# A change to a kernel

A Trainium2 kernel in Tile. Each change is traced through the code before it is run; then its result is given, and at the end why.

## The inputs

From the reference program:

~~~python
D_MODEL = 1024
BATCH = 1
SEQ = 256
DEPTH = 2
CHUNK = 64
N_A_LAYERS = DEPTH // 2
N_B_LAYERS = DEPTH - N_A_LAYERS
A_HEADS = 8
A_KEY_DIM = 128
A_VAL_DIM = D_MODEL // A_HEADS
A_FORGET_DIM = A_HEADS * A_KEY_DIM
A_IN_DIM = 2 * A_FORGET_DIM + 2 * D_MODEL
B_HEADS = 16
B_HEAD_DIM = D_MODEL // B_HEADS
B_DIM = B_HEADS * B_HEAD_DIM
B_PAST_CHUNKS = 8
B_BAND = (B_PAST_CHUNKS + 1) * CHUNK
REL_CLIP = 256
N_REL = REL_CLIP + CHUNK
FFN_DIM = -(-8 * D_MODEL // (3 * 256)) * 256
NORM_EPS = 1e-6
N_MOD = 6
MASK_VALUE = -1e30
MIN_FORGET = 1e-30
DEPTH_2 = 1
MEM_LEN = 256
EPS = 1e-6
HEAD_DIM = 64
ATTN_WIDTH = D_MODEL // 2
ATTN_Q_HEADS = ATTN_WIDTH // HEAD_DIM
ATTN_KV_HEADS = 2
ATTN_REP = ATTN_Q_HEADS // ATTN_KV_HEADS
KV_WIDTH = ATTN_KV_HEADS * HEAD_DIM
WINDOW = 128
ATTN_BLOCK = 128
SGU_WIDTH = D_MODEL - ATTN_WIDTH
SGU_GROUP_DIM = 64
SGU_GROUPS = SGU_WIDTH // SGU_GROUP_DIM
SGU_CHUNK = 128
IN_WIDTH = ATTN_WIDTH + 2 * KV_WIDTH + 2 * SGU_WIDTH
X_HEADS = 4
def setup_inputs(seed=0):
    out = dict(first_inputs(seed))
    for name, value in second_inputs(seed + 1).items():
        if name != "x":
            out[name + "_2"] = value
    return out
def setup_inputs(seed=0):
    import zlib
    import numpy as np
    out = dict(_drawn_inputs(seed))
    spreads = {}
    factors = {'norm_mix': 2.833,
     'a_out_norm': 3.177,
     'kv_norm': 8.0,
     'q_norm_2': 2.971,
     'attn_sinks_2': 3.686,
     'sgu_norm_2': 5.084,
     'norm_cross_2': 8.0,
     'norm_mem_2': 6.437,
     'cq_norm_2': 8.0,
     'ck_norm_2': 8.0,
     'norm_ffn_2': 8.0}
    for name, (base, spread) in spreads.items():
        noise = np.random.default_rng([zlib.crc32(name.encode()), seed]).standard_normal(out[name].shape)
        drawn = base * np.exp(spread * noise) if base else spread * noise
        out[name] = __import__('jax').numpy.asarray(drawn.astype(out[name].dtype))
    for name, factor in factors.items():
        out[name] = (out[name] * factor).astype(out[name].dtype)
    return out
~~~

## The kernel

This version passes the check below. Parts that the changes do not touch are left out, as marked.

~~~python
from collections import deque
from contextlib import ExitStack
from functools import partial
from itertools import chain, islice
import numpy as np
import concourse.bass as bass
import concourse.tile as tile
from concourse import mybir
from concourse.bass import ds
from concourse.masks import make_identity
F32 = mybir.dt.float32
F32R = mybir.dt.float32r
# ... lines 13 to 18 left out
PSUM = bass.MemoryType.PSUM
DRAM = bass.MemoryType.DRAM
P = 128
D = 1024
T = 256
KC = D // P
FFN = 2816
EPS = 1e-6
NEG = -1e30
NE = 32
# ... lines 29 to 34 stand in the diff
XB = 2
TB = 3
RL = 8
RA = 0.75
SEQ = ("rss", "srs", "srrs", "srs")
CAP = 64
COLS = {}
_n = 0
for _name, _w in [("nm0", 8), ("nf0", 8), ("nm1", 8), ("nf1", 8), ("kvn", 8), ("lb", 8), ("modb", 112),
# ... lines 44 to 68 left out
    before = i < j
# ... lines 70 to 76 left out
for _name, _w in [("masks", 192), ("before", 128), ("upto", 128), ("win", 256), ("iota", 257), ("two", 128)]:
    KOFF[_name] = (_n, _w)
    _n += _w
def build(tc, A, out, dbg=None):
    with ExitStack() as ctx:
        _build(ctx, tc, tc.nc, A, out, dbg or {})
def _build(ctx, tc, nc, A, out, dbg):
    cp = ctx.enter_context(tc.tile_pool(name="const", bufs=1))
# ... lines 85 to 91 stand in the diff
    gp = dense.enter_context(tc.tile_pool(name="dense", bufs=1))
    side = ctx.enter_context(ExitStack())
    sp = side.enter_context(tc.tile_pool(name="side", bufs=1, side="right"))
    def tap(name, ap):
        if name in dbg:
            nc.sync.dma_start(dbg[name], ap)
    h = cp.tile([P, KC, T], F32, name="h")
    crow = sp.tile([P, D], F32, tag="mt", name="crow", bufs=2)[0:1]
    nc.sync.dma_start(crow, A["rows"][:, ROWS["c"][0]:ROWS["c"][0] + D])
    for i in range(4):
        nc.sync.dma_start(h[:, 2 * i:2 * i + 2, :], A["xT"][i * 256:i * 256 + 256].rearrange("(k p) t -> p k t", p=P))
    cols = cp.tile([P, NCOL], F32, name="cols")
    nc.sync.dma_start(cols, A["cols"])
# ... lines 105 to 121 left out
    def kconst(pool, name):
        o, w = KOFF[name]
        t = pool.tile([P, w], F32, name="k_" + name)
        nc.sync.dma_start(t, A["consts"][:, o:o + w])
        return t
    def row(pool, name):
        o, w = ROWS[name]
        t = pool.tile([P, w], F32, name="row_" + name)
        src = A["rows"]
# ... lines 131 to 134 left out
    def uid(s):
        ctr[0] += 1
        return f"{s}{ctr[0]}"
# ... lines 138 to 143 left out
    def wtile(src, k=KC, n=512):
        src = src if isinstance(src, list) else [src]
        m = 2048 // n
        chunks = []
        for i in range(0, k, m):
            t = wslot(n)
            c = min(m, k - i)
            o = 0
            for x in src:
                wd = x.shape[-1]
                nc.sync.dma_start(t[:, :c, o:o + wd], x[i * P:(i + c) * P].rearrange("(k p) n -> p k n", p=P))
                o += wd
            chunks += [t[:, j, :] for j in range(c)]
        return chunks
    def split(raw, w=512, keep=lambda i: i):
        hi = gp.tile([P, w], F32R, tag="whi", name=uid("whi"), bufs=4)
        lo = gp.tile([P, w], F32R, tag="wlo", name=uid("wlo"), bufs=4)
        keep(nc.scalar.activation(hi, raw, AF.Copy))
        keep(nc.vector.tensor_sub(lo, raw, hi.bitcast(F32)))
        return hi, lo
    def mm3(o, lh, ll, rh, rl, first, last):
# ... lines 165 to 173 stand in the diff
    def pause(n):
        late.extend([lambda: None] * n)
    def flush():
        while late:
            late.popleft()()
    def tick():
        if late:
            late.popleft()()
        rate[1] += rate[0]
        while rate[1] >= 1 and rows_:
            rate[1] -= 1
            rows_.popleft()[1]()
        if not rows_:
            rate[1] = 0
    def steps_t(w, u, ps, n=512, ks=range(KC)):
        for i, k in enumerate(ks):
            hi, lo = split(w[k], n)
            for j in range(n // P):
                s = slice(j * P, (j + 1) * P)
                mm3(ps[j // 2][:, j % 2, :], hi[:, s], lo[:, s], u[0][:, k, :], u[1][:, k, :],
                    i == 0 and j % 2 == 0, i == KC - 1)
            tick()
            yield
    def steps_n(w, u, ps, n=512):
        for k in range(KC):
# ... lines 199 to 202 left out
            tick()
            yield
    def gemm_t(w, u, n=512, pool=None, ks=range(KC)):
        ps = [bank(pool) for _ in range(n // 256)]
        for _ in steps_t(w, u, ps, n, ks):
            pass
        return ps
    def flat2(pool=None):
        return [bank(pool).rearrange("p a b -> p (a b)") for _ in range(2)]
    def gemm_n(w, u, n=512, pool=None):
        ps = flat2(pool)
        for _ in steps_n(w, u, ps, n):
            pass
# ... lines 216 to 220 left out
    def inv_rms(ss, n, w=T, eps=0, pool=None):
        r, v, t = ((pool or tp_[0]).tile([P, w], F32, tag=f"rms_{x}{w}", name=uid(x), bufs=2 if x == "r" else 1) for x in "rvt")
        nc.scalar.activation(r, ss, AF.Ln, scale=1.0 / n, bias=epsc[:, eps:eps + 1])
        nc.scalar.activation(r, r, AF.Exp, scale=-0.5)
        nc.scalar.activation(v, ss, AF.Identity, scale=1.0 / n, bias=epsc[:, eps:eps + 1])
# ... lines 226 to 233 left out
    def sum_squares(src, scale=None, pool=pm, tag="mm"):
        ss = pool.tile([P, T], F32, tag=tag, name=uid("ss"))
        for kk in range(4):
            sq = tp_[0].tile([P, 2, T], F32, tag="sq", name=uid("sq"), bufs=2)
            if scale is None:
# ... lines 239 to 249 left out
    def put_u(u, k, src, gain, r, shift=None, keep=lambda i: i):
# ... lines 251 to 253 left out
        if shift is None:
            nc.scalar.activation(hi, t, AF.Copy)
            nc.vector.tensor_sub(lo, t, hi.bitcast(F32))
        else:
            keep(nc.scalar.activation(hi, t, AF.Identity, bias=shift))
# ... lines 259 to 272 left out
    for i in range(2):
        ps = bank(pa).rearrange("p a b -> p (a b)")
# ... lines 275 to 280 left out
    def mod_queue(g, gain=None):
        def one(j):
            w = sp.tile([P, D], F32, tag="mt", name=uid("mt"), bufs=2)
            nc.sync.dma_start(w, A["modT"][g, j * P:(j + 1) * P, :])
# ... lines 285 to 289 left out
    def mod_need(g):
        while any(x == g for x, _ in rows_):
            rows_.popleft()[1]()
    def mod_bias(g):
        o, _ = COLS["modb"]
        return cols[:, o + g * 8:o + g * 8 + 8]
    def mod_done(g, gain=None):
        nc.vector.tensor_add(modc[:, g, :], modr[:, g, :], mod_bias(g))
        if gain is not None:
            nc.vector.scalar_tensor_tensor(modc[:, g, :], modc[:, g, :], 1.0, colblk(gain), op0=ALU.add, op1=ALU.mult)
    def mcol(g):
        return lambda k: modc[:, g, k:k + 1]
    def residual(kk, ps, gate=None):
        if gate is None:
            nc.vector.tensor_add(hpair(kk), ps, hpair(kk))
        else:
            for k2 in range(2):
                k = 2 * kk + k2
                nc.vector.scalar_tensor_tensor(h[:, k, :], ps[:, k2, :], gate(k), h[:, k, :], op0=ALU.mult, op1=ALU.add)
    def out_proj(name, u, gate=None, done=None):
        for half in range(2):
            ps = gemm_t(wtile(A[name][:, half * 512:(half + 1) * 512]), u, pool=pa)
            for i in range(2):
                residual(2 * half + i, ps[i], gate)
            if done:
                done(half)
# ... lines 316 to 323 left out
    def mem_prepare():
        m = []
        for i in range(2):
            m.append(sp.tile([P, 4, T], F32, tag="mt", name=uid("mt"), bufs=2))
            nc.sync.dma_start(m[i], A["memT"][i * 512:i * 512 + 512].rearrange("(k p) t -> p k t", p=P))
        r = inv_rms(sum_squares(lambda kk: m[kk // 2][:, 2 * (kk % 2):2 * (kk % 2) + 2, :], None, pb, "bg"), D)
        for k in range(KC):
            late.append(partial(put_u, um, k, m[k // 4][:, k % 4, :], col("nmem", k), r))
    def mem_weight(name, c, pool=pb):
        w = sp.tile([P, KC, T], F32, tag="fw", name=uid("fw"))
# ... lines 334 to 345 stand in the diff
        for c in range(2):
            nc.tensor.matmul(ss, ones, sq[:, c * T:(c + 1) * T], start=c == 0, stop=c == 1)
        r = inv_rms(ss, 256)
        for c in range(2):
            nc.vector.scalar_tensor_tensor(e[:, c, :], e[:, c, :], col("ckn", c), r, op0=ALU.mult, op1=ALU.mult)
        nc.sync.dma_start(memk_d[:, 2 * hd:2 * hd + 2, :], e)
    def mem_v(c, pool=pb):
        w, ps, e = mem_weight("w_cv", c, pool)
# ... lines 354 to 366 left out
    ss = pm.tile([P, T], F32, tag="mm", name=uid("ss"))
# ... lines 368 to 373 left out
    fps = [[bank(pa) for _ in range(2)] for _ in range(2)]
    qps = [[bank(), bank()], [bank(), bank(pb)]]
# ... lines 376 to 378 left out
    parts = deque()
    def u_row(k):
        wm = wslot(D)
        for g in range(2):
            nc.sync.dma_start(wm[:, g, :], A["modT"][g, k * P:k * P + P, :])
        ws[k] = wslot(2048)
        nc.sync.dma_start(ws[k][:, 0, :], A["a_w_in"][k * P:k * P + P, 0:2048])
        one = slice(k, k + 1)
        mod_row(wm[:, 0, :], 0, k, keep)
        yield
        mod_row(wm[:, 1, :], 1, k, keep)
        yield
        keep(nc.scalar.activation(modc[:, 0, one], modr[:, 0, one], AF.Identity, bias=mod_bias(0)[:, one]))
        keep(nc.scalar.activation(modc[:, 1, one], modr[:, 1, one], AF.Identity, scale=col("nm0", k), bias=gb[:, one]))
        yield
        t = gp.tile([P, T], F32, tag="ut", name=uid("ut"), bufs=2)
        keep(nc.vector.scalar_tensor_tensor(t, h[:, k, :], mcol(1)(k), r, op0=ALU.mult, op1=ALU.mult))
        keep(nc.scalar.activation(u[0][:, k, :], t, AF.Identity, bias=mcol(0)(k)))
        yield
        keep(nc.vector.scalar_tensor_tensor(u[1][:, k, :], t, mcol(0)(k), u[0][:, k, :].bitcast(F32), op0=ALU.add, op1=ALU.subtract))
        yield
    def w_split(n):
# ... lines 401 to 405 left out
        yield
        keep(nc.vector.tensor_sub(lo, raw, hi.bitcast(F32)))
        yield
    for _ in chain(islice(row_ := u_row(0), 3), w_split(0), row_, w_split(1), w_split(2)):
        pass
    for n in range(4 * KC):
# ... lines 412 to 415 left out
        for c in SEQ[b]:
            next(row_ if c == "r" else sp_, None)
        hi, lo = parts.popleft()
        ps = (fps + qps)[n % 4]
# ... lines 420 to 422 left out
    with tc.tile_pool(name="hgrn", bufs=1, reuse_waits="tile") as hp:
# ... lines 424 to 443 left out
        def a_in(c):
            return wtile(A["a_w_in"][:, c * 512:(c + 1) * 512])
# ... lines 446 to 451 left out
        def f_head(hd, fast):
            if fast:
                nc.vector.tensor_scalar(kd[:, hd, :], f[:, hd, :], nomlb[:, hd:hd + 1], omlb[:, hd:hd + 1], op0=ALU.mult, op1=ALU.add)
            else:
                nc.scalar.activation(kd[:, hd, :], f[:, hd, :], AF.Identity, scale=nomlb[:, hd:hd + 1], bias=omlb[:, hd:hd + 1])
            nc.vector.tensor_scalar(f[:, hd, :], f[:, hd, :], omlb[:, hd:hd + 1], lb[:, hd:hd + 1], op0=ALU.mult, op1=ALU.add)
# ... lines 458 to 476 left out
        def blocks(hf):
            for j in range(4):
                for tt in range(2):
                    for bl in range(4):
                        yield j, tt, bl, 4 * hf + j, slice(tt * P + bl * 32, tt * P + bl * 32 + 32)
        def level(lv, hf):
            ah = at[:, 4 * hf:4 * hf + 4]
            if lv == 1:
                ps = bank().rearrange("p a (b c) -> p (a b) c", c=64)
                ps = ps.rearrange("p n (two c) -> p n two c", two=2)
                for j, tt, bl, hd, t in blocks(hf):
                    nc.tensor.matmul(ps[bl * 32:bl * 32 + 32, 2 * j + tt, :, :], kd[:, hd, t], qx[:, :, hd, t],
# ... lines 489 to 491 left out
            elif lv <= 16:
                ps = pm.tile([P, 8, 32], F32, tag="mm", name=uid("lv"))
                for j, tt, bl, hd, t in blocks(hf):
                    nc.tensor.matmul(ps[bl * 32:bl * 32 + 32, 2 * j + tt, :], kd[:, hd, t], qx[:, 1, hd, t],
# ... lines 496 to 502 left out
            elif lv == 32:
                ps = pm.tile([P, 4, 2, 32], F32, tag="mm", name=uid("l32"))
# ... lines 505 to 512 left out
            elif lv == 64:
                ps = pm.tile([P, 4, 2, 64], F32, tag="mm", name=uid("l64"))
# ... lines 515 to 519 left out
            else:
                ps = pm.tile([P, 4, P], F32, tag="mm", name=uid("l128"))
# ... lines 522 to 525 left out
        def v_steps(c):
            ps = flat2(pa)
            yield from steps_n(a_in(c), u, ps)
            for tt in range(2):
                nc.scalar.activation(v[:, tt, (c - 4) * 512:(c - 4) * 512 + 512], ps[tt], AF.Copy)
        def g_steps(c):
            ps = flat2(pa)
            yield from steps_n(a_in(c), u, ps)
# ... lines 534 to 536 left out
        fill = chain(v_steps(4), v_steps(5), g_steps(6), g_steps(7))
        for hf in range(2):
            for i in range(2):
                f_out(hf, i, fps[hf])
        next(fill)
        for hf in range(2):
# ... lines 543 to 545 left out
            next(fill)
            for i in range(2):
                q_out(hf, i, qps[hf])
            next(fill)
        for lv in (1, 2, 4, 8, 16, 32, 64, 128):
# ... lines 551 to 554 left out
            for hf in range(2):
# ... lines 556 to 558 left out
                next(fill, None)
                next(fill, None)
        for _ in fill:
            pass
        rate[0] = 0.75
        tap("v", v)
        table()
        oT = new_u()
        for hf in range(2):
# ... lines 568 to 574 stand in the diff
                    vs = slice(hd * P, hd * P + P)
                    nc.tensor.matmul(po[:, j, :], at[:, hd, tt, :], v[:, 0, vs], start=True, stop=tt == 0)
                    if tt == 1:
                        nc.tensor.matmul(po[:, j, :], at[:, hd, 2, :], v[:, 1, vs], start=False, stop=True)
                    sq = hp.tile([P, P], F32, tag="osq", name=uid("osq"), bufs=2)
                    nc.scalar.activation(sq, po[:, j, :], AF.Square, accum_out=ss[:, 4 * tt + j:4 * tt + j + 1])
            r = inv_rms(ss, P, 8, pool=gs)
            for tt in range(2):
                t = hp.tile([P, 4, P], F32, tag="ot", name=uid("ot"), bufs=2)
                for j in range(4):
                    hd = 4 * hf + j
                    nc.vector.scalar_tensor_tensor(t[:, j, :], pos[tt][:, j, :], r[:, 4 * tt + j:4 * tt + j + 1],
                                                   g[:, tt, hd * P:hd * P + P], op0=ALU.mult, op1=ALU.mult)
                tp = pm.tile([P, 4, P], F32, tag="mm", name=uid("tp"))
# ... lines 589 to 591 left out
                nc.scalar.activation(oT[0][o], tp, AF.Copy, scale=col("aon"))
                nc.vector.scalar_tensor_tensor(oT[1][o], tp, col("aon"), oT[0][o].bitcast(F32), op0=ALU.mult, op1=ALU.subtract)
        mem_v(0)
        mod_need(2)
        out_proj("a_w_out", oT, mcol(2))
    mod_need(4)
    tap("hm0", h)
    def ffn(layer, shift, scale, gate, filler):
        u = new_u()
        norm([(mcol(scale), mcol(shift), u)])
        filler()
        win, wout = A["ffn_w_in"][layer], A["ffn_w_out"][layer]
        with tc.tile_pool(name=f"ffn{layer}", bufs=2, reuse_waits="tile") as fp, \
                tc.tile_pool(name=f"fw{layer}", bufs=6, reuse_waits="tile") as fw:
            slots[:] = [fw] * 6 + [wp] * 6
            wcount[0] = 0
            acc = [bank(pa) for _ in range(4)]
            def second(bk, wo, hh, hl):
                for f2, half in ((0, 0), (1, 0), (0, 1), (1, 1)) if bk == 10 else ((0, 0), (0, 1), (1, 0), (1, 1)):
                        fc = bk * 2 + f2
                        hi, lo = split(wo[(bk % 2) * 2 + f2][:, half * 512:half * 512 + 512])
                        for j in range(4):
                            sl = slice(j * P, j * P + P)
                            mm3(acc[2 * half + j // 2][:, j % 2, :], hi[:, sl], lo[:, sl], hh[:, f2, :], hl[:, f2, :],
                                fc == 0 and j % 2 == 0, fc == 21)
                        tick()
            prev = None
            for bk in range(11):
                w = wtile([win[:, bk * 256:bk * 256 + 256], win[:, FFN + bk * 256:FFN + bk * 256 + 256]])
                if bk % 2 == 0:
                    nf = 4 if bk < 10 else 2
                    wo = wtile(wout[bk * 256:bk * 256 + nf * P, :], nf, D)
                ps = gemm_t(w, u)
                if prev is not None:
# ... lines 626 to 632 left out
                prev = (bk, wo, hh, hl)
# ... lines 634 to 636 left out
            for kk in range(4):
                residual(kk, acc[kk], mcol(gate))
# ... lines 639 to 645 left out
    def probabilities(ps, s, nk, nmax, sums, j):
        nc.scalar.activation(s[:, :nk], s[:, :nk], AF.Exp, bias=nmax[:, j:j + 1], accum_out=sums[:, j:j + 1])
    with tc.tile_pool(name="band", bufs=1, reuse_waits="tile") as bp:
# ... lines 649 to 651 left out
        for k in range(KC):
            put_u(u, k, h[:, k, :], mcol(13)(k), r, mcol(12)(k))
            pause(1 if k else 6)
            late.append(partial(put_u, u1, k, h[:, k, :], mcol(7)(k), r, mcol(6)(k)))
# ... lines 656 to 659 left out
        kT = bp.tile([P, 8, T], F32, name="kT")
        qz = bp.tile([P, 16, T], F32, name="qz")
        v = bp.tile([P, 2, D], F32, name="v1")
        nc.gpsimd.memset(qz[64:128, 0::2, :], 0.0)
        nc.gpsimd.memset(qz[0:64, 1::2, :], 0.0)
        def k_out(c, i, ps):
            nc.scalar.activation(kT[:, 4 * c + 2 * i:4 * c + 2 * i + 2, :], ps[i], AF.Copy)
        def v_out(c, tt, ps):
            nc.scalar.activation(v[:, tt, c * 512:c * 512 + 512], ps[tt], AF.Copy)
        def q_out(c, i, ps):
            h0 = 8 * c + 4 * i
            for e in range(2):
                rows = slice(64 * e, 64 * e + 64)
                nc.scalar.activation(qz[rows, h0 + e:h0 + 4:2, :], ps[i][rows], AF.Copy, scale=0.125)
        for c in range(2):
            ps = gemm_n(wtile(A["kv_w"][:, D + c * 512:D + c * 512 + 512]), u, pool=pa)
            late.extendleft([partial(v_out, c, tt, ps) for tt in range(2)])
        for c in range(2):
            ps = gemm_t(wtile(A["kv_w"][:, c * 512:c * 512 + 512]), u, pool=pa)
            late.extendleft([partial(k_out, c, i, ps) for i in range(2)])
        flush()
        for c in range(2):
            ps = gemm_t(wtile(A["b_w_q"][:, c * 512:c * 512 + 512]), u1, pool=pa)
# ... lines 683 to 693 stand in the diff
                hd = 2 * j + e
# ... lines 695 to 714 stand in the diff
                vs = slice((2 * j + e) * 64, (2 * j + e) * 64 + 64)
                ptp = pm.tile([P, 3, P], F32, tag="mm", name=uid("pt"))
# ... lines 717 to 723 stand in the diff
                    nc.scalar.activation(pT, ptp, AF.Copy)
                nc.tensor.matmul(po[rows, :], v[:, 0, vs], pT[:, 0:2, :].rearrange("p a b -> p (a b)"),
# ... lines 726 to 733 stand in the diff
    ffn(1, 9, 10, 11, lambda: mem_k(1))
    tap("hf1", h)
    with tc.tile_pool(name="blk2", bufs=1, reuse_waits="tile") as bp:
        sgun = row(bp, "sgun")
        sink = row(bp, "sink")
        win = kconst(bp, "win")
        upto = kconst(bp, "upto")
        two = kconst(bp, "two")
# ... lines 742 to 745 left out
        mem_k(2)
        qz = bp.tile([P, 8, T], F32, name="qz2")
        nc.gpsimd.memset(qz[64:128, 0::2, :], 0.0)
        nc.gpsimd.memset(qz[0:64, 1::2, :], 0.0)
        kT = bp.tile([P, T], F32, name="kT2")
# ... lines 751 to 756 left out
        nc.sync.dma_start(sw, A["sgu_wT"].rearrange("g j i -> j g i"))
        sb = bp.tile([P, 4, P], F32, name="sb")
        for e in range(2):
            src = A["sgu_b"]
            nc.sync.dma_start(sb[64 * e:64 * e + 64], bass.AP(tensor=src.tensor, offset=src.offset + e * P,
                                                              ap=[[0, 64], [2 * P, 4], [1, P]]))
        def q_out(i, ps):
            sq = squares(ps[i])
            ss = pm.tile([P, 512], F32, tag="mm", name=uid("ss"))
            nc.tensor.matmul(ss, two, sq, start=True, stop=True)
            r = inv_rms(ss, 64, 512, pool=bp)
            for e in range(2):
                rows = slice(64 * e, 64 * e + 64)
                nc.vector.scalar_tensor_tensor(qz[rows, 4 * i + e:4 * i + 4:2, :], ps[i][rows], qn8[rows, :],
                                               r[rows, :].rearrange("p (a b) -> p a b", a=2), op0=ALU.mult, op1=ALU.mult)
        def kv_out(ps):
            sq = squares(ps[:, 0, :], T)
            ss = pb.tile([P, T], F32, tag="bg", name=uid("ss"))
# ... lines 775 to 778 left out
            nc.vector.scalar_tensor_tensor(kT, ps[:, 0, :], col("kn"), r, op0=ALU.mult, op1=ALU.mult)
            tp = pm.tile([P, 2, P], F32, tag="mm", name=uid("vt"))
# ... lines 781 to 783 left out
        def x1_update():
            r1 = inv_rms(sum_squares(hpair), D, pool=bp)
            yield
            for k in range(KC):
                nc.vector.scalar_tensor_tensor(h[:, k, :], h[:, k, :], col("fin", k), r1, op0=ALU.mult, op1=ALU.mult)
                yield
        def ug_steps():
            w = wtile(A["w_in"][:, 1024:1536])
            pt, pn = bank(pa), bank(pa)
            for k in range(KC):
# ... lines 794 to 800 left out
                tick()
                yield
            nc.scalar.activation(uT[:, 2:4, :], pt, AF.Copy)
            nc.scalar.activation(g[:, :, 0:256], pn, AF.Copy)
            w = wtile(A["w_in"][:, 1536:1792], KC, 256)
            pn = bank(pb)
            for k in range(KC):
# ... lines 808 to 811 left out
                tick()
                yield
            png.append(pn)
        def pair(j):
            mx = small("mx2", 24, bufs=4)
            ss_ = []
            for e in range(2):
                hd = 2 * j + e
                ps = bank()
                for tt in range(2):
                    nk = P * (tt + 1)
                    nc.tensor.matmul(ps[:, tt, :nk], qz[:, hd, tt * P:tt * P + P], kT[:, :nk], start=True, stop=True)
                    s = bp.tile([P, T], F32, tag="s", name=uid("s"), bufs=8)
                    nc.vector.tensor_tensor_reduce(s[:, :nk], ps[:, tt, :nk], win[:, T - nk:], 1.0, -3e38,
                                                   op0=ALU.add, op1=ALU.max, accum_out=mx[:, 2 * e + tt:2 * e + tt + 1])
                    ss_.append((s, nk))
                sk = sink[:, j + 4 * e:j + 4 * e + 1]
                nc.vector.tensor_scalar(mx[:, 4 + 2 * e:6 + 2 * e], mx[:, 2 * e:2 * e + 2], sk, -1.0, op0=ALU.max, op1=ALU.mult)
                nc.vector.tensor_scalar(mx[:, 16 + 2 * e:18 + 2 * e], mx[:, 4 + 2 * e:6 + 2 * e], sk, None, op0=ALU.add)
            yield
            nc.scalar.activation(mx[:, 20:24], mx[:, 16:20], AF.Exp)
            for i, (s, nk) in enumerate(ss_):
                nc.scalar.activation(s[:, :nk], s[:, :nk], AF.Exp, bias=mx[:, 4 + i:5 + i], accum_out=mx[:, 8 + i:9 + i])
            nc.vector.tensor_add(mx[:, 8:12], mx[:, 8:12], mx[:, 20:24])
            nc.vector.reciprocal(mx[:, 12:16], mx[:, 8:12])
            for i, (s, nk) in enumerate(ss_):
                nc.vector.tensor_scalar_mul(s[:, :nk], s[:, :nk], mx[:, 12 + i:13 + i])
            yield
            po = poa[j // 2][:, j % 2, :]
            for e in range(2):
                rows = slice(64 * e, 64 * e + 64)
                ptp = pm.tile([P, 3, P], F32, tag="mm", name=uid("pt"))
                nc.tensor.transpose(ptp[:, 0, :], ss_[2 * e][0][:, 0:P], ident)
                nc.tensor.transpose(ptp[:, 1, :], ss_[2 * e + 1][0][:, 0:P], ident)
                nc.tensor.transpose(ptp[:, 2, :], ss_[2 * e + 1][0][:, P:T], ident)
                pT = bp.tile([P, 3, P], F32, tag="pT", name=uid("pT"), bufs=3)
                if e:
                    nc.vector.tensor_copy(pT, ptp)
                else:
                    nc.scalar.activation(pT, ptp, AF.Copy)
                vs = slice(64 * e, 64 * e + 64)
                nc.tensor.matmul(po[rows, :], v[:, 0, vs], pT[:, 0:2, :].rearrange("p a b -> p (a b)"),
                                 start=j % 2 == 0, stop=False, skip_group_check=True)
                nc.tensor.matmul(po[rows, P:], v[:, 1, vs], pT[:, 2, :], start=False, stop=True, skip_group_check=True)
            yield
        def gating():
# ... lines 858 to 866 left out
            yield
            ssb = pb.tile([P, T], F32, tag="bg", name=uid("ss"))
            for pp in range(2):
                ps = bank()
# ... lines 871 to 885 left out
                yield
# ... lines 887 to 889 left out
            yield
        ps = gemm_t(wtile(A["w_in"][:, 0:512]), u, pool=pa)
        late += [partial(q_out, i, ps) for i in range(2)]
        nc.vector.tensor_mul(sw, sw, upto[:, None, :].to_broadcast([P, 8, P]))
        ps = gemm_t(wtile(A["w_in"][:, 512:1024]), u, pool=pa)
# ... lines 895 to 898 left out
        fill = ug_steps()
        def fills(n):
            for _ in range(n):
                next(fill, None)
        fills(3)
        x1 = x1_update()
        next(x1)
        pairs = [pair(j) for j in range(4)]
        poa = None
        for step, n in enumerate((1, 2, 2, 2, 1, 0)):
            if step == 2:
                poa = [bank(pa) for _ in range(2)]
            for j in range(4):
                if 0 <= step - j < 3:
                    next(pairs[j])
            fills(n)
        sg = bp.tile([P, 4, T], F32, name="sg2")
        ssa = pm.tile([P, T], F32, tag="mm", name=uid("ss"))
# ... lines 917 to 922 left out
        mem_v(3, pm)
# ... lines 924 to 931 left out
        next(gate_steps)
# ... lines 933 to 935 left out
        for half in range(2):
            ps = [bank(pa) for _ in range(2)]
            halves.append((ps, steps_t(wtile(A["w_out"][:, half * 512:half * 512 + 512]), u, ps)))
        for i in range(8):
            next(halves[i // 4][1])
            if i >= 5:
                next(gate_steps, None)
            next(x1, None)
        for half in range(2):
            for _ in halves[half][1]:
                pass
            for i in range(2):
                residual(2 * half + i, halves[half][0][i])
    tap("x2", h)
    if True:
        u = new_u()
        norm([(lambda k: col("ncr", k), None, u)])
        mem_k(3)
        mkv = []
        def load_head(hd):
            if hd < 4:
                mkv.append([bp.tile([P, 2, T], F32, tag=x, name=uid(x), bufs=2) for x in ("mk", "mv")])
                nc.sync.dma_start(mkv[hd][0], memk_d[:, 2 * hd:2 * hd + 2, :])
                nc.sync.dma_start(mkv[hd][1], memv_d[:, :, hd * 256:hd * 256 + 256])
        side.close()
        mc = ctx.enter_context(tc.tile_pool(name="moe_c", bufs=1, side="right", reuse_waits="tile"))
        before = kconst(mc, "before")
        iota = kconst(mc, "iota")
        rw = ctx.enter_context(tc.tile_pool(name="moe_r", bufs=NR, side="right", reuse_waits="tile"))
        wr = rw.tile([P, KC, 256], F32, tag="w", name="wr")[:, :, 0:40]
        nc.sync.dma_start(wr, A["wr"].rearrange("(k p) n -> p k n", p=P))
        nc.vector.tensor_mul(wr, wr, colblk("nf2")[:, :, None].to_broadcast([P, KC, 40]))
        cross = ctx.enter_context(ExitStack())
        bp = cross.enter_context(tc.tile_pool(name="cross", bufs=1, side="right", reuse_waits="tile"))
# ... lines 970 to 974 left out
        def q_out(hd, ps):
            sq = squares(ps)
            ss = pm.tile([P, T], F32, tag="mm", name=uid("ss"))
# ... lines 978 to 980 left out
            for c in range(2):
                nc.vector.scalar_tensor_tensor(cqT[:, 2 * hd + c, :], ps[:, c, :], cq16[:, c:c + 1], r,
                                               op0=ALU.mult, op1=ALU.mult)
        def head(hd):
            mx = small("mx3", 8, bufs=4)
            ss_ = []
            for tt in range(2):
                ps = pm.tile([P, T], F32, tag="mm", name=uid("s"))
                for c in range(2):
                    nc.tensor.matmul(ps, cqT[:, 2 * hd + c, tt * P:tt * P + P], mkv[hd][0][:, c, :], start=c == 0, stop=c == 1)
                s = bp.tile([P, T], F32, tag="s", name=uid("s"), bufs=4)
                nc.vector.tensor_reduce(mx[:, tt:tt + 1], ps, AX.X, ALU.max, negate=True)
                nc.scalar.activation(s, ps, AF.Exp, bias=mx[:, tt:tt + 1], accum_out=mx[:, 2 + tt:3 + tt])
# ... lines 994 to 997 left out
            yield
            ptp = bank()
# ... lines 1000 to 1002 left out
            pT = bp.tile([P, 2, T], F32, tag="pT", name=uid("pT"), bufs=2)
            nc.scalar.activation(pT, ptp, AF.Copy)
            yield
            po = bank()
            for c in range(2):
                for kt in range(2):
                    nc.tensor.matmul(po[:, c, :], mkv[hd][1][:, kt, c * P:c * P + P], pT[:, kt, :],
                                     start=kt == 0, stop=kt == 1)
            put_hl(oT[0][:, 2 * hd:2 * hd + 2, :], oT[1][:, 2 * hd:2 * hd + 2, :], po)
            load_head(hd + 2)
            yield
        heads = [head(hd) for hd in range(4)]
        def go(hd):
            return lambda: next(heads[hd])
        ps = gemm_t(wtile(A["w_cq"][:, 0:512]), u, pool=pa)
        late += [partial(q_out, i, ps[i]) for i in range(2)]
        late += [lambda: None] * CP + [go(0), lambda: None, go(0)]
        ps = gemm_t(wtile(A["w_cq"][:, 512:1024]), u, pool=pa)
        flush()
        oT = new_u()
        co = []
        for half in range(2):
            acc = [bank(pa) for _ in range(2)]
            co.append((acc, steps_t(wtile(A["w_co"][:, half * 512:half * 512 + 512]), oT, acc)))
        for x in CSEQ:
# ... lines 1028 to 1031 left out
            elif x == "x":
                next(co[0][1])
            elif x == "y":
                next(co[1][1])
            else:
                next(heads[int(x)])
        cross.close()
        cw = ctx.enter_context(tc.tile_pool(name="moe_x", bufs=3, side="right", reuse_waits="tile"))
        lg = bank(pb).rearrange("p a b -> p (a b)")[:, 0:80].rearrange("p (t e) -> p t e", t=2)
        rows = {}
        ssn = small("ssn", 4, bufs=1)
        def logits(k, keep=lambda i: i):
            for tt in range(2):
# ... lines 1045 to 1052 stand in the diff
            nc.scalar.activation(sq, ps, AF.Square, accum_out=ssn[:, 2 * half + tt:2 * half + tt + 1])
            rows[half, tt] = ps
        for _ in range(4):
            next(co[0][1])
        next(co[0][1], None)
        for i in range(2):
            residual(i, co[0][0][i])
        next(co[1][1])
        late += [partial(token_rows, 0, tt) for tt in range(2)] + [partial(logits, k) for k in range(4)]
        for _ in co[1][1]:
            pass
        for i in range(2):
            residual(2 + i, co[1][0][i])
# ... lines 1066 to 1068 left out
        for tt in range(2):
# ... lines 1070 to 1074 left out
    with tc.tile_pool(name="moe_w", bufs=NL, reuse_waits="tile") as lw, \
            tc.tile_pool(name="moe", bufs=1, reuse_waits="tile") as bp:
# ... lines 1077 to 1081 left out
        for tt in range(2):
# ... lines 1083 to 1090 left out
        for tt in range(2):
            nc.vector.max(tl[:, tt], loc[:, tt])
            nc.vector.max_index(lidx[:, tt], tl[:, tt], loc[:, tt])
        ex = small("ex", 4, bufs=1).rearrange("p (t e) -> p t e", t=2)
        nc.vector.scalar_tensor_tensor(ex, gi.to_broadcast([P, 2, 2]), 8.0, lidx[:, :, 0:2], op0=ALU.mult, op1=ALU.add)
        o12 = bp.tile([P, 2, 2, NE], F32, name="o12")
        nc.vector.tensor_tensor(o12, iota[:, None, None, 0:NE].to_broadcast([P, 2, 2, NE]),
                                ex[:, :, :, None].to_broadcast([P, 2, 2, NE]), op=ALU.is_equal)
# ... lines 1099 to 1105 stand in the diff
            gsel = bp.tile([P, 2, 2, CAP], F32, tag="gsel", name=uid("gsel"))
            for tt in range(2):
                nc.vector.tensor_tensor(gsel[:, tt], rk[:, tt, es, None].to_broadcast([P, 2, CAP]),
                                        iota[:, None, places].to_broadcast([P, 2, CAP]), op=ALU.is_equal)
            return gsel
        nc.vector.scalar_tensor_tensor(rk, rps[:, 0:2, :], 1.0, oh, op0=ALU.add, op1=ALU.mult)
        gsel = select(slice(0, 2))
        xg = [bp.tile([P, 2, 512], F32, name=f"xg{half}") for half in range(2)]
        for half in range(2):
            for tt in range(2):
                nc.scalar.activation(xg[half][:, tt, :], rows[half, tt], AF.Copy, scale=rn[:, tt:tt + 1])
# ... lines 1117 to 1119 left out
        for tt in range(2):
            nc.scalar.activation(eg[:, tt], lg[:, tt, 0:4], AF.Exp, scale=rn[:, tt:tt + 1], bias=gt[:, 0, tt:tt + 1],
# ... lines 1122 to 1130 left out
        nc.vector.tensor_mul(gt[:, 7, :], gt[:, 7, :], gt[:, 2, :])
        gw = bp.tile([P, 2, NE], F32, name="gw")
        for tt in range(2):
            nc.vector.tensor_scalar_mul(o12[:, tt, 0, :], o12[:, tt, 0, :], gt[:, 6, tt:tt + 1])
            nc.vector.scalar_tensor_tensor(gw[:, tt, :], o12[:, tt, 1, :], gt[:, 7, tt:tt + 1], o12[:, tt, 0, :],
                                           op0=ALU.mult, op1=ALU.add)
        tap("gw", gw)
        def gather(gsel, keep=lambda i: i):
# ... lines 1139 to 1145 stand in the diff
                nc.scalar.activation(xe[k // 4][:, k % 4, :], ps, AF.Copy, scale=col("nf2", k))
                yield
        def load_pair(src, last=False):
            w = {}
            for nm in ("w1", "w3"):
                for kh in range(2):
                    for e in range(2):
                        t = wslot(512)
# ... lines 1154 to 1156 left out
            for half in range(2):
                ts = [wslot(512) for _ in range(2)]
                parts = 2 if last and half else 1
                n = 512 // parts
                for o in range(0, 512, n):
                    for e in range(2):
                        c0 = half * 512 + o
                        nc.sync.dma_start(ts[e][:, :, o:o + n], src("w2", e)[:, c0:c0 + n].rearrange("(k p) n -> p k n", p=P))
                for e in range(2):
                    for c in range(4):
                        w["w2", e, half, c] = ts[e][:, c, :]
            return w
        def hidden(w, xe, feed=None, keep=lambda i: i):
            hps = [pm.tile([P, 512], F32, tag="mm", name=uid("h")) for _ in range(2)]
            for i, nm in enumerate(("w1", "w3")):
                for k in range(KC):
                    for e in range(2):
                        keep(nc.tensor.matmul(hps[i][e * 64:e * 64 + 64, :], xe[k][:, e * 64:e * 64 + 64],
                                              w[nm, e, k], start=k == 0, stop=k == KC - 1))
                    if feed:
                        next(feed, None)
# ... lines 1178 to 1183 left out
        def outputs(w, hs, scat, done=None):
            tp = pm.tile([P, 4, P], F32, tag="mm", name=uid("ht"))
# ... lines 1186 to 1189 left out
            for half in range(2):
                n = 256 if done and half else 512
                for o in range(0, 512, n):
                    yp = pm.tile([P, 512], F32, tag="mm", name=uid("y"))
                    for c in range(4):
                        for e in range(2):
                            nc.tensor.matmul(yp[e * 64:e * 64 + 64, :n], hT[:, c, e * 64:e * 64 + 64],
                                             w["w2", e, half, c][:, o:o + n], start=c == 0, stop=c == 3)
                    ys = bp.tile([P, 512], F32, tag="t", name=uid("ys"), bufs=TB)
                    nc.scalar.activation(ys[:, :n], yp[:, :n], AF.Copy)
                    for i in range(n // 256):
                        kk = 2 * half + o // 256 + i
                        ap = bank(pa)
                        for k2 in range(2):
                            nc.tensor.matmul(ap[:, k2, :], ys[:, i * 256 + k2 * P:i * 256 + k2 * P + P], scat, start=True, stop=True)
                        residual(kk, ap)
                        if done:
                            done(kk)
        def scatter_matrix(gsel, e0):
            gwt = bp.tile([P, 2, 2, CAP], F32, tag="gwt", name=uid("gwt"), bufs=1)
            tp = pm.tile([P, T], F32, tag="mm", name=uid("st"))
# ... lines 1211 to 1219 left out
        def whole(feed):
            xe = next(feed)
            for _ in feed:
                pass
            return xe
        feed = gather(gsel, keep)
        xe = next(feed)
        for _ in range(GL):
            next(feed)
        sc = None
        for e0 in range(0, NE, 2):
            last = e0 == NE - 2
            w = load_pair(lambda nm, e: A[nm][e0 + e], last)
            hps = hidden(w, xe, feed, *([keep] if e0 == 0 else []))
            hs = gated(hps)
            if e0 == 0:
                sc = scatter_matrix(gsel, slice(0, 2))
            scat = sc
            if not last:
                gsel = select(slice(e0 + 2, e0 + 4))
                feed = gather(gsel)
                xe = whole(feed)
# ... lines 1242 to 1248 stand in the diff
        cnti = bp.tile([P, 1], I32, name="cnti")
        nc.vector.tensor_copy(cnti, cnt[:, 0:1])
        most = nc.values_load(cnti[0:1, 0:1], min_val=0, max_val=T)
        with tc.If(most > CAP):
            with tc.For_i(CAP, T, CAP) as r0:
                with tc.For_i(0, NE, 2) as e0:
                    gsel = select(ds(e0, 2), ds(r0 + 1, CAP))
                    xe = whole(gather(gsel))
                    wcount[0] = 0
                    w = load_pair(lambda nm, e: A[nm][ds(e0 + e, 1)].rearrange("o k n -> (o k) n"))
                    sc = scatter_matrix(gsel, ds(e0, 2))
                    outputs(w, gated(hidden(w, xe)), sc)
            for kk in range(4):
                write(kk)
def arrange(inputs):
# ... lines 1264 to 1266 left out
    pair = np.concatenate([np.concatenate([np.arange(64) + 64 * j, np.arange(64) + 64 * (j + 4)]) for j in range(4)])
    vec = {"nm0": g["norm_mix"][0], "nf0": g["norm_ffn"][0], "nm1": g["norm_mix"][1], "nf1": g["norm_ffn"][1],
# ... lines 1269 to 1271 left out
           "ona": g["out_norm_attn_2"][pair], "ons": g["out_norm_sgu_2"], "ncr": g["norm_cross_2"],
# ... lines 1273 to 1282 left out
    for n in ("a_w_in", "a_w_out", "b_w_q", "b_w_o"):
# ... lines 1284 to 1287 left out
    a["w_in"] = np.ascontiguousarray(np.concatenate([wi[:, pair], wi[:, 512:]], 1))
    wo = g["w_out_2"]
    a["w_out"] = np.ascontiguousarray(np.concatenate([wo[pair], wo[512:]]))
# ... lines 1291 to 1294 left out
    a["wr"] = np.ascontiguousarray(np.concatenate(
        [g["w_router_group_2"], g["w_router_group_2"], g["w_router_expert_2"].transpose(1, 0, 2).reshape(D, NE),
        ], 1))
    return a
def kernel(**inputs):
# ... lines 1300 to 1303 left out
    A = {n: nc.dram_tensor("in_" + n, a.shape, mybir.dt.from_np(a.dtype), kind="ExternalInput").ap()
         for n, a in arrays.items()}
    o = nc.dram_tensor("out_y", (D, T), F32, kind="ExternalOutput").ap()
    with tile.TileContext(nc) as tc:
        build(tc, A, o)
    r = run_bass_kernel_spmd(nc, [{"in_" + n: a for n, a in arrays.items()}], core_ids=[0])
    return np.ascontiguousarray(r.results[0]["out_y"].T)[None]
~~~

## The check

Each version is built for the chip and then run in the instruction-level simulator with its race detector on. The run must end, and the outputs must be finite and agree with the reference within bounds. A version can fail by a data race, a semaphore race, a deadlock, NaN or inf, wrong values, a read of memory that it has not written, or a refusal by the build. The simulator fills memory that was never written with NaN and refuses most reads of bytes that still belong to an earlier tile. Tile gives a tile its slot at its first write; tiles of one tag take their slots in the order in which the code first writes them, while other ready work may be reordered; a deadlock over slots is found when the kernel is built.

## Change 1, to the kernel above

~~~diff
--- before.py
+++ after.py
@@ -29,6 +29,10 @@
 NR = 9
 NL = 3
 MP = 2
+SB = 12
+PB = 2
+AS = 4
+FS = (0, 2, 2, 2, 2, 2, 2, 2, 1, 1)
 GL = 2
 CP = 2
 CSEQ = "p1q0x1x21yyx3xy2y233"
@@ -85,7 +89,7 @@
     gs = ctx.enter_context(tc.tile_pool(name="stats", bufs=1))
     wp = ctx.enter_context(tc.tile_pool(name="weights", bufs=6))
     pm = ctx.enter_context(tc.tile_pool(name="mm", bufs=3, space=PSUM))
-    pa = ctx.enter_context(tc.tile_pool(name="acc", bufs=4, space=PSUM))
+    pa = ctx.enter_context(tc.tile_pool(name="acc", bufs=1, space=PSUM))
     pb = ctx.enter_context(tc.tile_pool(name="bg", bufs=1, space=PSUM))
     dp = ctx.enter_context(tc.tile_pool(name="dram", bufs=1, space=DRAM))
     dense = ctx.enter_context(ExitStack())
@@ -165,9 +169,15 @@
         nc.tensor.matmul(o, lh, rh, start=first, stop=False, skip_group_check=True)
         nc.tensor.matmul(o, lh, rl, start=False, stop=False, skip_group_check=True)
         nc.tensor.matmul(o, ll, rh, start=False, stop=last, skip_group_check=True)
+    ring = deque(range(4))
+    def acc_bank(shape):
+        ring.rotate(-1)
+        return pa.tile(shape, F32, tag=f"acc{ring[-1]}", name=uid("acc"))
     def bank(pool=None):
         pool = pool or pm
-        return pool.tile([P, 2, T], F32, tag={pm: "mm", pa: "acc", pb: "bg"}[pool], name=uid("ps"))
+        if pool is pa:
+            return acc_bank([P, 2, T])
+        return pool.tile([P, 2, T], F32, tag={pm: "mm", pb: "bg"}[pool], name=uid("ps"))
     rows_ = deque()
     rate = [0.0, 0.0]
     late = deque()
@@ -334,12 +344,16 @@
         nc.sync.dma_start(w, A[name][:, c * 256:c * 256 + 256].rearrange("(k p) n -> p k n", p=P))
         return w, bank(pool), sp.tile([P, 2, T], F32, tag="fe", name=uid("fe"))
     def mem_k(hd):
+        for _ in mem_k_steps(hd):
+            pass
+    def mem_k_steps(hd):
         w, ps, e = mem_weight("w_ck", hd)
         for k in range(KC):
             hi, lo = split(w[:, k, :], 256)
             for j in range(2):
                 s = slice(j * P, (j + 1) * P)
                 mm3(ps[:, j, :], hi[:, s], lo[:, s], um[0][:, k, :], um[1][:, k, :], k == 0 and j == 0, k == KC - 1)
+            yield
         nc.scalar.activation(e, ps, AF.Copy)
         sq = squares(e)
         ss = pb.tile([P, T], F32, tag="bg", name=uid("ss"))
@@ -568,7 +582,7 @@
             ss = small("oss", 8)
             pos = []
             for tt in range(2):
-                po = (pa if hf else pm).tile([P, 4, P], F32, tag="acc" if hf else "mm", name=uid("po"))
+                po = acc_bank([P, 4, P]) if hf else pm.tile([P, 4, P], F32, tag="mm", name=uid("po"))
                 pos.append(po)
                 for j in range(4):
                     hd = 4 * hf + j
@@ -683,11 +697,7 @@
             late.extendleft([partial(q_out, c, i, ps) for i in range(2)])
         flush()
         oT = new_u()
-        for j in range(8):
-            if j == 3:
-                mem_k(0)
-            for _ in range(2):
-                tick()
+        def pair(j):
             mx = small("mx", 16, bufs=4)
             ss_ = []
             for e in range(2):
@@ -695,20 +705,22 @@
                 bias = bp.tile([P, T], F32, tag="bias", name=uid("bias"), bufs=3)
                 nc.sync.dma_start(bias, A["relb"][hd])
                 nc.gpsimd.memset(bias[0:64, 192:256], NEG)
+                ps = bank(pa)
                 for tt in range(2):
                     nk = P * (tt + 1)
-                    ps = pa.tile([P, T], F32, tag="acc", name=uid("s"))
-                    nc.tensor.matmul(ps[:, :nk], qz[:, hd, tt * P:tt * P + P], kT[:, j, :nk], start=True, stop=True)
-                    s = bp.tile([P, T], F32, tag="s", name=uid("s"), bufs=10)
-                    nc.vector.tensor_tensor_reduce(s[:, :nk], ps[:, :nk], bias[:, T - nk:], 1.0, -3e38,
+                    nc.tensor.matmul(ps[:, tt, :nk], qz[:, hd, tt * P:tt * P + P], kT[:, j, :nk], start=True, stop=True)
+                    s = bp.tile([P, T], F32, tag="s", name=uid("s"), bufs=SB)
+                    nc.vector.tensor_tensor_reduce(s[:, :nk], ps[:, tt, :nk], bias[:, T - nk:], 1.0, -3e38,
                                                    op0=ALU.add, op1=ALU.max, accum_out=mx[:, 2 * e + tt:2 * e + tt + 1])
                     ss_.append((s, nk))
             nc.vector.tensor_scalar_mul(mx[:, 4:8], mx[:, 0:4], -1.0)
+            yield
             for i, (s, nk) in enumerate(ss_):
                 nc.scalar.activation(s[:, :nk], s[:, :nk], AF.Exp, bias=mx[:, 4 + i:5 + i], accum_out=mx[:, 8 + i:9 + i])
             nc.vector.reciprocal(mx[:, 12:16], mx[:, 8:12])
             for i, (s, nk) in enumerate(ss_):
                 nc.vector.tensor_scalar_mul(s[:, :nk], s[:, :nk], mx[:, 12 + i:13 + i])
+            yield
             po = pm.tile([P, T], F32, tag="mm", name=uid("po"))
             for e in range(2):
                 rows = slice(64 * e, 64 * e + 64)
@@ -717,7 +729,7 @@
                 nc.tensor.transpose(ptp[:, 0, :], ss_[2 * e][0][:, 0:P], ident)
                 nc.tensor.transpose(ptp[:, 1, :], ss_[2 * e + 1][0][:, 0:P], ident)
                 nc.tensor.transpose(ptp[:, 2, :], ss_[2 * e + 1][0][:, P:T], ident)
-                pT = bp.tile([P, 3, P], F32, tag="pT", name=uid("pT"), bufs=3)
+                pT = bp.tile([P, 3, P], F32, tag="pT", name=uid("pT"), bufs=PB)
                 if e:
                     nc.vector.tensor_copy(pT, ptp)
                 else:
@@ -726,8 +738,35 @@
                                  start=True, stop=False, skip_group_check=True)
                 nc.tensor.matmul(po[rows, P:], v[:, 1, vs], pT[:, 2, :], start=False, stop=True, skip_group_check=True)
             put_hl(oT[0][:, j, :], oT[1][:, j, :], po)
+            yield
+        pairs = [pair(j) for j in range(8)]
+        fill = mem_k_steps(0)
+        acc0 = None
+        for step, n in enumerate(FS):
+            for _ in range(2):
+                tick()
+            for j in range(8):
+                if 0 <= step - j < 3:
+                    next(pairs[j])
+            for _ in range(n):
+                if acc0 is None and step >= AS:
+                    wo = [wtile(A["b_w_o"][:, half * 512:half * 512 + 512]) for half in range(2)]
+                    acc0 = [bank(pa) for _ in range(2)]
+                    held = [ring.pop(), ring.pop()]
+                    fill = chain(fill, steps_t(wo[0], oT, acc0))
+                next(fill, None)
+        for _ in fill:
+            pass
+        ring.extend(held)
+        ring.rotate(2)
         mod_need(8)
-        out_proj("b_w_o", oT, mcol(8))
+        for i in range(2):
+            residual(i, acc0[i], mcol(8))
+        acc1 = [bank(pa) for _ in range(2)]
+        for _ in steps_t(wo[1], oT, acc1):
+            pass
+        for i in range(2):
+            residual(2 + i, acc1[i], mcol(8))
     mod_need(10)
     tap("hm1", h)
     mod_queue(11)
@@ -1045,8 +1084,7 @@
                 keep(nc.tensor.matmul(lg[:, tt, :], h[:, k, tt * P:tt * P + P], wr[:, k, :], start=k == 0 and tt == 0,
                                       stop=k == KC - 1, skip_group_check=True))
         def token_rows(half, tt):
-            pool = pa if half else pm
-            ps = pool.tile([P, 512], F32, tag="acc" if half else "mm", name=uid("xg"))
+            ps = acc_bank([P, 512]) if half else pm.tile([P, 512], F32, tag="mm", name=uid("xg"))
             for k in range(4):
                 nc.tensor.transpose(ps[:, k * P:k * P + P], h[:, 4 * half + k, tt * P:tt * P + P], ident)
             sq = gp.tile([P, 512], F32, tag="sq", name=uid("sq"), bufs=2)
@@ -1099,7 +1137,7 @@
         oh = bp.tile([P, 2, NE], F32, name="oh")
         nc.vector.tensor_add(oh, o12[:, :, 0, :], o12[:, :, 1, :])
         rk = bp.tile([P, 2, NE], F32, name="rk")
-        rps = pa.tile([P, 3, NE], F32, tag="acc", name=uid("rk"))
+        rps = acc_bank([P, 3, NE])
         nc.tensor.matmul(rps[:, 0:2, :], before, oh, start=True, stop=False, skip_group_check=True)
         nc.tensor.matmul(rps[:, 1, :], ones, oh[:, 0, :], start=False, stop=True, skip_group_check=True)
         def select(es, places=slice(1, CAP + 1)):
@@ -1139,7 +1177,7 @@
             xe = [bp.tile([P, 4, P], F32, tag="xe", name=uid("xe"), bufs=XB) for _ in range(2)]
             yield [x[:, k, :] for x in xe for k in range(4)]
             for k in range(KC):
-                ps = pa.tile([P, P], F32, tag="acc", name=uid("xe"))
+                ps = acc_bank([P, P])
                 for tt in range(2):
                     keep(nc.tensor.matmul(ps, xg[k // 4][:, tt, k % 4 * P:k % 4 * P + P],
                                           gsel[:, tt].rearrange("p e s -> p (e s)"), start=tt == 0, stop=tt == 1))
@@ -1242,7 +1280,7 @@
                 sc = scatter_matrix(gsel, slice(e0 + 2, e0 + 4))
             outputs(w, hs, scat, write if last else None)
         cnt = small("cnt", 8, F32, 1)
-        cps = pa.tile([P, NE], F32, tag="acc", name=uid("cn"))
+        cps = acc_bank([P, NE])
         nc.tensor.matmul(cps, ones, oh[:, 0, :], start=True, stop=False)
         nc.tensor.matmul(cps, ones, oh[:, 1, :], start=False, stop=True)
         nc.vector.tensor_reduce(cnt[:, 0:1], cps, AX.X, ALU.max)
~~~

### Trace

1. The diff, in order.
   - Constants SB, PB, AS and FS are added.
   - Pool `pa` goes from `bufs=4` to `bufs=1`.
   - `ring` and `acc_bank` are added with tags acc0..acc3, and `bank(pa)` uses them.
   - `mem_k` becomes a generator, with a wrapper of the old name.
   - `po` in hgrn takes `acc_bank`.
   - The band loop becomes three-stage `pair(j)` generators. One [P,2,T] bank now serves each head, tag `s` has 12 buffers and `pT` has 2.
   - `b_w_o` is interleaved with two banks held out of the ring.
   - `token_rows`, `rps`, the gather's `ps` and `cps` take `acc_bank`.

2. PSUM budget. `pm` holds 3, `pa` holds four tags of one bank each, and `pb` holds 1, which makes 8 banks. The largest `acc_bank` shape is [P,4,P], [P,512] or [P,2,T], each 2048 B and so one bank. The Trainium skill's PSUM page gives 8 banks of 2 KiB. It fits.

3. Ring mechanics. With `ring` = [0,1,2,3], `rotate(-1)` gives [1,2,3,0] and `ring[-1]` is 0. Calls therefore return 0,1,2,3,0, and call n shares its bank with call n+4. A cycle needs tile n to be accessed in code after tile n+4's first write. Is there such a place outside the band?

4. hgrn. `fps` takes four consecutive tags. All `f_out` calls are traced before the first `next(fill)`, which opens `v_steps(4)` on the tags of `fps[0]`. Each of the v and g steps takes two and copies them out before the tags return. The two `po` banks for hf=1 are read before `out_proj` comes round to them. `ffn` takes all four tags after the last `residual`, and its `gemm_t(w, u)` uses `pm`.

5. Band projections. The v gemm for c=0 takes two tags, and its `v_out` calls go to the front of `late`. The c=1 gemm has eight ticks and pops both before the k gemm writes those tags. The k and q gemms follow the same distance, with `flush()` between them. No overlap.

6. blk2. The two gemms are calls 0-3, `ug_steps` 4,5, `poa` 6,7 and the halves 8-11. `pt`/`pn` stay live past the first `poa` write, because only 6 fills come before it. Calls 2,3 must therefore already be free, which the old four slots demanded too. Both halves are live together, so the same holds for `poa`. The lines reading `poa` are left out.

7. Cross and moe. `co` takes four tags. Half 1's banks are the second `w_cq` gemm's. In CSEQ, "p" and "q" precede the first "y"; what they do is left out, but four accumulators were live in the old code as well. `token_rows(1, ...)` takes n and n+1, and `rps` takes n+2. The gather's first banks are n+3 and then n+4 (row 0's bank), whose reads into `xg` are printed before `feed = gather(gsel, keep)`. `ap`, the gather's `ps` and `cps` are each written and read at once. These close in forward order.

8. Band pair, stage 0. `ps = bank(pa)`; tt=0 writes columns 0..127 and tt=1 writes 256..511, both with `start=True, stop=True`. Does the second start damage the first result? The skill's PSUM page says such a start clears only the bits, not the data, and neither group accumulates further. VectorE reading half 0 while TensorE writes half 1 would be a bank collision, but it is one tile and Tile serialises same-bank pairs within a tensor.

9. Slots for the stages. At step t the order is pair t-2 stage 2, pair t-1 stage 1, pair t stage 0. `s` takes 4 per pair. At step 3, pair 3 writes into pair 0's slots, and pair 0's transposes were traced at step 2, so 12 suffice. `mx` has 4 buffers against at most 3 live pairs. `bias` is consumed within stage 0. `pT` with 2 buffers is consumed at once. In `pm`, stage 2 uses ptp, po and ptp, which is 3 banks, and no yield falls inside.

10. `mem_k_steps(0)` now holds `pb`'s single bank across yields. Could a tick take `bg` meanwhile and deadlock? `flush()` emptied `late` and the stages add nothing to it. `rows_` runs `mod_row`, whose body is left out. But `u_row` calls it while `fps + qps` hold all eight banks (4 `pa`, 3 `pm`, 1 `pb`), so it needs no new bank. The tail copies `ps` to `e` before `ss` writes `bg`. `um` is complete, since `flush()` ran and `mem_v(0)` had run in hgrn.

11. Fill counts. FS gives 0,2,2,2 for steps 0-3, so six k steps of mem_k. Step 4 allocates `acc0` and runs k=6,7. At step 5 the first `next` finishes mem_k's tail and goes on to `steps_t` k=0, then k=1. Step 6 runs k=2,3 and step 7 runs 4,5. Step 8 runs 6 and step 9 runs 7. `put_hl` for pair j is traced at step j+2: pair 5 at step 7, pair 6 at step 8, pair 7 at step 9, each ahead of the fills in that step. Every oT row has its writer before its reader, the tightest being k=5, 6 and 7.

12. Held banks. Before `acc0` the ring is [X,Y,a,b]; two calls make [a,b,X,Y]. `ring.pop()` twice gives `held` = [Y,X] and leaves [a,b]. Pairs 5, 6 and 7 use only a and b, reading each in stage 0. X and Y last belonged to pair 3 or 4 and were read already. Afterwards `extend` gives [a,b,Y,X] and `rotate(2)` gives [Y,X,a,b]. `acc1` thus takes Y and X, after both `residual(i, acc0[i])` calls. `acc0` is traced on every build because `AS` = 4 and FS[4] is 2, so `held` exists.

13. Accumulation. `steps_t` starts each bank only at i=0 and even j; the odd half relies on cleared bits. Nothing else writes X or Y between k steps. `mod_need(8)` precedes the residuals that use `mcol(8)`.

14. Weights. `wo` takes 2 slots per half, four in all, against `wp`'s 6. wo[1] waits unread while no other `wslot` call occurs in the steps. The slot list at that point is left out.

15. Space. `s` adds 2 × 1024 B and `pT` drops 1536 B, a net 512 B per partition. The total cannot be formed from the printed lines.

16. Weighing. No fault was found. The riskiest new access is `steps_t(wo[0], oT, acc0)` reading oT rows while later pairs run on two ring tags. It is closed by running `next(pairs[j])` before the fills of each step and by `held = [ring.pop(), ring.pop()]`. What remains is 512 B of SBUF and unseen lines. The forecast is a pass.

Verdict before the run: it passes the check (chance of passing: 87 in 100).

### Result

The version passed the check.

## Why change 1 passed

A near version read memory that it had not written, or went out of bounds:

~~~text
RuntimeError: Attempt to read data for sbuf tensor uh965_5846 (id: 909) accessed memory that's potentially conflicting with
  - uh784_4894 (line 258, 
~~~

From that version to this one:

~~~diff
--- before.py
+++ after.py
@@ -33,5 +33,5 @@
 PB = 2
 AS = 4
-FS = (0, 2, 2, 2, 2, 2, 2, 2, 2, 2)
+FS = (0, 2, 2, 2, 2, 2, 2, 2, 1, 1)
 GL = 2
 CP = 2
~~~

The easiest place to break is the early start of the `b_w_o` product. `steps_t(wo[0], oT, acc0)` reads row k of `oT`, while `put_hl(oT[0][:, j, :], ...)` writes row j in pair j's third stage, at step j+2.

Each `next(fill, None)` runs one k. The first eight run `mem_k`. With the passing `FS`, steps 1 to 4 spend those eight; steps 5, 6 and 7 run `oT` rows 0-1, 2-3 and 4-5; step 8 runs row 6 and step 9 row 7. `next(pairs[j])` stands before the fills, so rows 5, 6 and 7 are written in the very step that reads them.

The near version has 2 in place of 1 at steps 8 and 9. Its step 8 runs rows 6 and 7, but pair 7 writes row 7 only at step 9. Tile orders a read only behind writes that the code has already made, so row 7 is read while its bytes still belong to an earlier tile. The message says this of `uh965_5846` against `uh784_4894`. That `uh965` is `oT` is likely, since `new_u` is left out. The rule (write before read in code order) comes from the code and from the checker's stated refusal, shown in the message.

On a chip. No chip run of this version is shown, and a pass in the simulator leaves that open.

The trace in hindsight. The forecast was right, and step 11 decided it: 8 fills for `mem_k`, then rows 0 to 7, with row 7 at step 9 behind pair 7. That is exactly the margin the near version lost. Step 12's ring count holds on recount: six calls on two tags return [a,b], and `acc1` takes Y then X. Step 10 rests on an inference about `mod_row`, whose body is left out; steps 6 and 7 lean on unseen readers of `poa` and on unseen CSEQ branches; step 14 leaves the slot list open. The pass settles these doubts for the checker, and also step 15's net 512 B, since the build found space.

To carry over. When a consumer generator is interleaved with the producers of its operand, count its `next` calls per step, including those an earlier chained generator uses up, and check that each row's writer comes earlier in the code, above all in the last steps.
